# A change to a kernel

A Trainium2 kernel in Tile. Each change is traced through the code before it is run; then its result is given, and at the end why.

## The inputs

From the reference program:

~~~python
D_MODEL = 1024
BATCH = 1
SEQ = 1024
DEPTH = 1
DEC_BATCH = 8
DEC_SEQ = 4
PAST_LEN = 8192
PAGE_SIZE = 128
M_HEADS = 4
M_DK = D_MODEL // 8
M_DV = D_MODEL // 8
M_WIDTH = M_HEADS * M_DV
M_CHUNK = 128
A_HEADS = 8
A_KV_HEADS = 2
A_GROUP = A_HEADS // A_KV_HEADS
A_HEAD_DIM = 64
A_WIDTH = A_HEADS * A_HEAD_DIM
A_KV_WIDTH = A_KV_HEADS * A_HEAD_DIM
WINDOW = 128
ROT_DIM = A_HEAD_DIM // 4
ROPE_THETA = 500000.0
NORM_EPS = 1e-6
IN_SIZES = (M_HEADS * M_DK, M_HEADS * M_DK, M_WIDTH, M_HEADS, M_HEADS, M_WIDTH, M_WIDTH,
            A_WIDTH, A_KV_WIDTH, A_KV_WIDTH, A_WIDTH, D_MODEL, D_MODEL)
IN_COLS = sum(IN_SIZES)
kernel_name = 'hybrid_mlstm_swa_sink_step'
_drawn_inputs = setup_inputs
def setup_inputs(seed: int = 0) -> dict:
    key = jax.random.key(seed)
    ks = jax.random.split(key, 24)
    f32 = jnp.float32
    cw = min(WINDOW, PAST_LEN)
    nrm = lambda k, shape, s: jax.random.normal(k, shape, f32) * s
    b_f = jnp.linspace(3.0, 6.0, M_HEADS, dtype=f32)[None, :] + nrm(ks[17], (DEPTH, M_HEADS), 0.1)
    return {
        'x_prompt': nrm(ks[0], (BATCH, SEQ, D_MODEL), 1.0),
        'x_sample': nrm(ks[1], (DEC_BATCH, DEC_SEQ, D_MODEL), 1.0),
        'state_C': nrm(ks[2], (DEPTH, DEC_BATCH, M_HEADS, M_DK, M_DV), 1.0),
        'state_n': nrm(ks[3], (DEPTH, DEC_BATCH, M_HEADS, M_DK), 1.0),
        'state_m': jax.random.uniform(ks[4], (DEPTH, DEC_BATCH, M_HEADS), f32, 0.0, 2.0),
        'cache_k': nrm(ks[5], (DEPTH, DEC_BATCH, cw, A_KV_HEADS, A_HEAD_DIM), 1.0),
        'cache_v': nrm(ks[6], (DEPTH, DEC_BATCH, cw, A_KV_HEADS, A_HEAD_DIM), 1.0),
        'c_prompt': nrm(ks[7], (BATCH, D_MODEL), 1.0),
        'c_sample': nrm(ks[8], (DEC_BATCH, D_MODEL), 1.0),
        'w_ada': nrm(ks[9], (DEPTH, D_MODEL, 3 * D_MODEL), 0.5 * D_MODEL ** -0.5),
        'b_ada': nrm(ks[10], (DEPTH, 3 * D_MODEL), 0.02),
        'g_norm': 1.0 + nrm(ks[11], (DEPTH, D_MODEL), 0.02),
        'w_in': nrm(ks[12], (DEPTH, D_MODEL, IN_COLS), D_MODEL ** -0.5),
        'b_igate': nrm(ks[13], (DEPTH, M_HEADS), 0.1) - 1.0,
        'b_fgate': b_f,
        'g_mnorm': 1.0 + nrm(ks[14], (DEPTH, M_WIDTH), 0.02),
        'sinks': nrm(ks[15], (DEPTH, A_HEADS), 1.0),
        'w_m_out': nrm(ks[16], (DEPTH, M_WIDTH, D_MODEL), M_WIDTH ** -0.5),
        'w_a_out': nrm(ks[18], (DEPTH, A_WIDTH, D_MODEL), A_WIDTH ** -0.5),
        'w_out': nrm(ks[19], (DEPTH, D_MODEL, D_MODEL), D_MODEL ** -0.5),
        'g_final': 1.0 + nrm(ks[20], (D_MODEL,), 0.02),
    }
def setup_inputs(seed=0):
    import zlib
    import numpy as np
    out = dict(_drawn_inputs(seed))
    spreads = {}
    factors = {}
    for name, (base, spread) in spreads.items():
        noise = np.random.default_rng([zlib.crc32(name.encode()), seed]).standard_normal(out[name].shape)
        drawn = base * np.exp(spread * noise) if base else spread * noise
        out[name] = __import__('jax').numpy.asarray(drawn.astype(out[name].dtype))
    for name, factor in factors.items():
        out[name] = (out[name] * factor).astype(out[name].dtype)
    return out
~~~

## The kernel

This version passes the check below. Parts that the changes do not touch are left out, as marked.

~~~python
from contextlib import ExitStack
import numpy as np
import concourse.bacc as bacc
import concourse.bass as bass
import concourse.tile as tile
from concourse import mybir
from concourse.bass_utils import run_bass_kernel_spmd
F32 = mybir.dt.float32
F32R = mybir.dt.float32r
I32 = mybir.dt.int32
BF16 = mybir.dt.bfloat16
AF = mybir.ActivationFunctionType
ALU = mybir.AluOpType
AX = mybir.AxisListType
PSUM = bass.MemoryType.PSUM
DRAM = bass.MemoryType.DRAM
D = 1024
SEQ = 1024
NB = 8
NT = 4
NS = NB * NT
T = SEQ + NS
NH = 4
PAST = 8192
WIN = 128
EPS = 1e-6
NEG = -1e30
KT = D // 128
PIECES = ((0, 384), (384, 384), (768, 288))
GROUPS = ((0, 1, 2), (3, 4, 5), (6, 7))
C_ID, C_S9, C_TRI, C_CM, C_AM, C_TS, C_CS, C_RS, C_S32, C_BM = 0, 128, 137, 265, 393, 649, 681, 713, 745, 777
C_END = 785
def shape_constants():
# ... lines 34 to 41 left out
    s = np.arange(NS)
    ok = (s[:, None] // NT == s[None] // NT) & (s[:, None] <= s[None])
    c[:NS, C_TS:C_TS + NS] = ok
    c[:NS, C_CS:C_CS + NS] = np.where(ok, 0, NEG)
    c[:NH, C_RS:C_RS + NS] = np.where(s % NT == 0, NEG, 0)[None]
    for r in range(9):
        c[r::32, C_S9 + r] = 1
    for r in range(NS):
        c[r::32, C_S32 + r] = 1
    c[:NS, C_BM:C_BM + NB] = s[:, None] // NT == np.arange(NB)[None]
    inv = (f(500000.0) ** (-np.arange(0, 16, 2, dtype=f) / f(16))).astype(f)
    pos = np.concatenate([np.arange(SEQ), PAST + s % NT]).astype(f)
    ang = (pos[None, :] * inv[:, None]).astype(f)
    cs, sn = np.cos(ang).astype(f), np.sin(ang).astype(f)
# ... lines 56 to 62 left out
    r = np.arange(128)
    t = r % NT
    sm = np.full((128, 2, WIN + NS), NEG, f)
    for u in range(2):
        b = u * 4 + r // 32
        sm[:, u, :WIN] = np.where(np.arange(WIN)[None] > t[:, None], 0, NEG)
        sm[:, u, WIN:] = np.where((s[None] // NT == b[:, None]) & (s[None] % NT <= t[:, None]), 0, NEG)
    return c, rope, sm
def job_columns():
    o = np.cumsum([0, 512, 512, 512, 4, 4, 512, 512, 512, 128, 128, 512, 1024])
    mq, mk, mv, mi, mf, mo, mz, aq, ak, av, az, gm, ga = (int(v) for v in o)
    i = np.arange(128)
    pair = lambda g: (i // 64 * 4 + g) * 64 + i % 64
    cols = {("ak", 0): ak + i, ("av", 0): av + i}
    for g in range(4):
# ... lines 78 to 82 left out
    for d in range(KT):
        cols["ga", d] = ga + d * 128 + i
        cols["gm", d] = gm + d * 128 + i
    return cols, np.arange(mi, mi + 8), np.concatenate([pair(g) for g in range(4)])
JOBS = {n: i for i, n in enumerate(job_columns()[0])}
class Side:
    def __init__(self, limits):
        self.now = 0.0
        self.streams = {n: {"max": m, "gap": g, "wait": [], "live": [], "next": 0.0} for n, (m, g) in limits.items()}
    def add(self, stream, gen):
        self.streams[stream]["wait"].append(gen)
    def step(self, st, item):
        try:
            item[1] = self.now + next(item[0])
        except StopIteration:
            st["live"].remove(item)
    def tick(self):
        for st in self.streams.values():
            if st["wait"] and len(st["live"]) < st["max"] and self.now >= st["next"]:
                st["live"].append([st["wait"].pop(0), self.now])
                st["next"] = self.now + st["gap"]
            for item in list(st["live"]):
                if self.now >= item[1]:
                    self.step(st, item)
                    break
    def finish(self, *names):
        for n in names:
            st = self.streams[n]
            while st["wait"] or st["live"]:
                if not st["live"]:
                    st["live"].append([st["wait"].pop(0), self.now])
                item = st["live"][0]
                self.now = max(self.now, item[1])
                self.step(st, item)
def body(tc, a):
    nc = tc.nc
    with ExitStack() as ctx:
        cp = ctx.enter_context(tc.tile_pool(name="cp", bufs=1))
        sp = ctx.enter_context(tc.tile_pool(name="sp", bufs=1))
        ps = ctx.enter_context(tc.tile_pool(name="ps", bufs=1, space=PSUM))
        dp = ctx.enter_context(tc.tile_pool(name="dp", bufs=1, space=DRAM))
        def pg(shape, name):
            return ps.tile(shape, F32, tag="g", bufs=2, name=name)
        def pa(shape, name):
            return ps.tile(shape, F32, tag="a", bufs=2, name=name)
        def pb(shape, name):
            return ps.tile(shape, F32, tag="b", bufs=2, name=name)
        def po(shape, name):
            return ps.tile(shape, F32, tag="o", bufs=2, name=name)
        def zt(shape, name, dt=F32):
            return sp.tile(shape, dt, tag="z", bufs=20, name=name)
        def ht(shape, name, dt=F32):
            return sp.tile(shape, dt, tag="half", bufs=7, name=name)
        def sm(shape, name, bufs=3, dt=F32):
            return sp.tile(shape, dt, tag=name, bufs=bufs, name=name)
        V, S, G = nc.vector, nc.scalar, nc.gpsimd
        dma = nc.sync.dma_start
        side = Side({"m": (1, 0.0), "a": (2, 6.0), "x": (1, 0.0)})
        last_pe = [None]
        def in_order(ins):
            i = getattr(ins, "ins", ins)
            if last_pe[0] is not None:
                tc.add_manual_dep(i, last_pe[0].name, mybir.DependencyInfo(
                    mybir.DependencyClass.NoSync, mybir.DependencyReason.DATA), reason="order of the products")
            last_pe[0] = i
        def mm(out, lhsT, rhs, start, stop, share=1):
            n = int(np.prod(rhs.shape[1:]))
            side.now += max(n, 250) / 2400 if rhs.dtype == F32R else max(n * 4 // share, 128) / 2400
            in_order(nc.tensor.matmul(out, lhsT, rhs, start=start, stop=stop))
        def tr(out, in_, idn):
            side.now += 0.11
            in_order(nc.tensor.transpose(out, in_, idn))
        def recip_sqrt(v, shape, name):
            yi = sm(shape, name + "_y", 2)
            w = sm(shape, name + "_w", 2)
            V.tensor_scalar(yi.bitcast(I32), v.bitcast(I32), 1, None, op0=ALU.logical_shift_right)
            V.tensor_scalar(yi.bitcast(I32), yi.bitcast(I32), -1, 0x5F3759DF, op0=ALU.mult, op1=ALU.add)
            V.tensor_scalar(v, v, -0.5, None, op0=ALU.mult)
            for _ in range(3):
                V.tensor_tensor(w, yi, yi, op=ALU.mult)
                V.tensor_tensor(w, w, v, op=ALU.mult)
                V.scalar_tensor_tensor(yi, w, 1.5, yi, op0=ALU.add, op1=ALU.mult)
            return yi
        cst = cp.tile([128, C_END], F32, name="cst")
        dma(cst[:, :C_TRI], a["cst"][:, :C_TRI])
        ident = cst[:, C_ID:C_ID + 128]
        tri = cst[:, C_TRI:C_TRI + 128]
        cmask = cst[:, C_CM:C_CM + 128]
        amask = cst[:, C_AM:C_AM + 256]
        ones = tri[:1]
        cT = ht([128, KT, 9], "cT")
        dma(cT, a["cT"])
        vec = cp.tile([128, 36], F32, name="vec")
        dma(vec, a["vec"])
        gmn, bada, gnorm = vec[:, 0:4], vec[:, 4:28], vec[:, 28:36]
        def load_x(p):
            kn = 2 if p < 2 else 3
            ts = []
            for k in range(0, KT, kn):
                m = min(kn, KT - k)
                t = zt([128, m, PIECES[p][1]], f"x{p}_{k}")
                dma(t, a[f"xT{p}"][:, k:k + m])
                ts += [t[:, i] for i in range(m)]
            return ts
        xT = [load_x(p) for p in range(3)]
        ct = ht([128, KT, 9], "ct")
        S.activation(ct, cT, AF.Tanh, scale=0.5)
        V.scalar_tensor_tensor(ct, ct, 1.0, cT, op0=ALU.add, op1=ALU.mult)
        c32 = cp.tile([128, KT, 32], F32, name="c32")
        V.memset(c32, 0.0)
        V.tensor_scalar(c32[:, :, 0:9], ct, 0.5, None, op0=ALU.mult)
        def ada_load(chunk, name):
            raws = []
            for kk in range(KT // 2):
                raw = zt([128, 2, 512], f"adar_{name}{kk}")
                dma(raw, a["w_ada"][chunk, :, 2 * kk:2 * kk + 2])
                raws.append(raw)
            return raws
        def ada_chunk(raws, name, done):
            acc = pb([128, 512], f"ada_{name}")
            for k in range(KT):
                j = 32 * (k % 4)
                mm(acc[j:j + 32], c32[:, k], raws[k // 2][:, k % 2], start=(k < 4), stop=(k >= 4))
                yield 1.0
            mS = ht([128, 512], f"adas_{name}")
            S.copy(mS, acc)
            yield 2.5
            tp = pb([128, 4, 9], f"adat_{name}")
            for j in range(4):
                mm(tp[:, j], mS[:, j * 128:(j + 1) * 128], cst[:, C_S9:C_S9 + 9], start=True, stop=True)
            done(tp)
        A = cp.tile([128, KT, 9], F32, name="A")
        B = cp.tile([128, KT, 9], F32, name="B")
        gateT = cp.tile([128, KT, 9], F32, name="gateT")
        b1 = cp.tile([128, KT], F32, name="b1")
        V.tensor_scalar(b1, bada[:, 8:16], 1.0, None, op0=ALU.add)
        V.tensor_scalar(gmn, gmn, 0.5, None, op0=ALU.mult)
        def bc9(v, j):
            return v[:, 4 * j:4 * j + 4].unsqueeze(2).to_broadcast((128, 4, 9))
        def scale_done(j):
            def f(tp):
                o = A[:, 4 * j:4 * j + 4]
                V.tensor_tensor(o, tp, bc9(b1, j), op=ALU.add)
                V.tensor_tensor(o, o, bc9(gnorm, j), op=ALU.mult)
            return f
        def shift_done(j):
            return lambda tp: V.tensor_tensor(B[:, 4 * j:4 * j + 4], tp, bc9(bada[:, 0:8], j), op=ALU.add)
        def gate_done(j):
            return lambda tp: V.tensor_tensor(gateT[:, 4 * j:4 * j + 4], tp, bc9(bada[:, 16:24], j), op=ALU.add)
        hh = sp.tile([128, KT, T], F32R, tag="hh", bufs=1, name="hh")
        hl = sp.tile([128, KT, T], F32R, tag="hl", bufs=1, name="hl")
        one = cp.tile([128, 128], F32, name="one")
        V.memset(one, 1.0)
        def x_sq(p):
            c0, n = PIECES[p]
            acc = po([128, 384], f"xs{p}")
            for k in range(KT):
                sq = ht([128, 384], "xsq")
                S.activation(sq[:, :n], xT[p][k], AF.Square)
                j = 32 * (k % 4)
                mm(acc[j:j + 32, :n], one[:, 0:32], sq[:, :n], start=(k < 4), stop=(k >= 4))
            sums = ht([128, 384], "xsum")
            S.copy(sums[:, :n], acc[:, :n])
            return sums
        def x_rs(ps_, sums):
            blocks = [(p, i, min(128, PIECES[p][1] - i * 128)) for p in ps_ for i in range(3)]
            nb = len(blocks)
            cols = pg([128, nb], f"xc{ps_[0]}")
            for j, (p, i, m) in enumerate(blocks):
                mm(cols[:m, j:j + 1], sums[p][:, i * 128:i * 128 + m], cst[:, C_S9:C_S9 + 1], start=True, stop=True)
            ssq = cp.tile([128, nb], F32, name=f"ssq{nb}")
            if m < 128:
                V.memset(ssq[:, nb - 1:nb], 1.0)
                V.tensor_scalar(ssq[:m, nb - 1:nb], cols[:m, nb - 1:nb], 1.0 / D, EPS, op0=ALU.mult, op1=ALU.add)
            full = nb - (m < 128)
            V.tensor_scalar(ssq[:, :full], cols[:, :full], 1.0 / D, EPS, op0=ALU.mult, op1=ALU.add)
            rs = recip_sqrt(ssq, [128, nb], f"xr{nb}")
            dgs = {p: ht([128, 384], f"xdg{p}") for p in ps_}
            for j, (p, i, m) in enumerate(blocks):
                V.tensor_scalar(dgs[p][:m, i * 128:i * 128 + m], ident[:m, :m], rs[:m, j:j + 1], None, op0=ALU.mult)
            return dgs
        def x_rows(p, dg):
            rows = (pa, pa, pg)[p]([128, 384], f"xb{p}")
            for i in range(3):
                m = min(128, PIECES[p][1] - i * 128)
                c = slice(i * 128, i * 128 + m)
                mm(rows[:, c], one[:m], dg[:m, c], start=True, stop=True)
            return rows
        def x_mul(p, rows, ks):
            for k in ks:
                V.tensor_tensor(xT[p][k], xT[p][k], rows[:, :PIECES[p][1]], op=ALU.mult)
        def h_part(k, p):
            c0, n = PIECES[p]
            m = n if p < 2 else 256
            x = xT[p][k]
            S.activation(x[:, :m], x[:, :m], AF.Identity, bias=B[:, k, 0:1], scale=A[:, k, 0:1])
            if p == 2:
                xv = x[:, 256:288].rearrange("p (b t) -> p b t", t=NT)
                bb = lambda m: m[:, k, 1:9].unsqueeze(2).to_broadcast((128, NB, NT))
                V.tensor_tensor(xv, xv, bb(A), op=ALU.mult)
                V.tensor_tensor(xv, xv, bb(B), op=ALU.add)
            V.tensor_copy(hh[:, k, c0:c0 + n], x)
            V.tensor_tensor(hl[:, k, c0:c0 + n], x, hh[:, k, c0:c0 + n].bitcast(F32), op=ALU.subtract)
        def weights(src, kn, name):
            raw = sp.tile([128, kn, 128], F32, tag="wr", bufs=2, name="wr_" + name)
            dma(raw, src)
            return raw, kn, name
        def split_weights(raw, kn, name, eng):
            lo = sp.tile([128, kn, 128], F32R, tag="wl", bufs=2, name="wl_" + name)
            hi = sp.tile([128, kn, 128], F32R, tag="wh", bufs=2, name="wh_" + name)
            S.copy(hi, raw)
            eng.tensor_tensor(lo, raw, hi.bitcast(F32), op=ALU.subtract)
            return hi, lo
        banks = [pg]
        def piece(w, rh, rl, kn, name, p, evac):
            wh, wl = w
            c0, n = PIECES[p]
            banks.append(banks.pop(0))
            acc = banks[-1]([128, 384], f"g_{name}{p}")
            o = acc[:, :n]
# ... lines 303 to 309 left out
            side.tick()
        h_hi = lambda k, c0, n: hh[:, k, c0:c0 + n]
        h_lo = lambda k, c0, n: hl[:, k, c0:c0 + n]
        ready, loaded = {}, {}
        def preload(n):
            if n[0] in ("w_mo", "w_ao"):
                loaded[n] = weights(a[n[0]][n[1]], 4, f"{n[0]}{n[1]}")
            else:
                loaded[n] = weights(a["w1"][JOBS[n]], KT, f"{n[0]}{n[1]}")
        def prefetch(n, eng=V):
            if n is not None and n not in ready:
                if n not in loaded:
                    preload(n)
                ready[n] = split_weights(*loaded.pop(n), eng)
        order = []
        def job_part(n, p, evac, rh=h_hi, rl=h_lo, kn=KT):
            piece(ready[n], rh, rl, kn, f"{n[0]}{n[1]}", p, evac)
        def job(n, evac, rh=h_hi, rl=h_lo, kn=KT):
            prefetch(n)
            i = order.index(n)
            prefetch(order[i + 1] if i + 1 < len(order) else None)
            for p in range(3):
                job_part(n, p, evac, rh, rl, kn)
            del ready[n]
        def gate_load():
            w = ht([128, KT, 32], "wg")
            G.memset(w, 0.0)
            dma(w[:, :, 0:8], a["wg"])
            bias = cp.tile([128, 8], F32, name="gbias")
            dma(bias[:, 0:4], a["b_igate"].to_broadcast((128, 4)))
            dma(bias[:, 4:8], a["b_fgate"].to_broadcast((128, 4)))
            return w, bias
        def gate_piece(w, zg, p):
            c0, n = PIECES[p]
            acc = pg([128, 384], f"gg{p}")
            for k in range(KT):
                j = 32 * (k % 4)
                mm(acc[j:j + 32, :n], w[:, k], xT[p][k], start=(k < 4), stop=(k >= 4))
            S.copy(zg[:, c0:c0 + n], acc[:, :n])
        st = {}
        def gates(zg, bias):
            gp = pb([128, 9, 8], "gp")
            for c in range(9):
                n = 128 if c < 8 else NS
                mm(gp[:n, c], zg[:, c * 128:c * 128 + n], cst[:, C_S9:C_S9 + 8], start=True, stop=True)
            ig = cp.tile([128, 36], F32, name="ig")
            x = cp.tile([128, 36], F32, name="fx")
            for t, o in ((ig, 0), (x, 4)):
                V.memset(t, 0.0)
                V.tensor_tensor(t[:, 0:32].rearrange("p (h c) -> p h c", c=8),
                                gp[:, 0:8, o:o + 4].rearrange("p c h -> p h c"),
                                bias[:, o:o + 4].unsqueeze(2).to_broadcast((128, 4, 8)), op=ALU.add)
                V.tensor_tensor(t[:NS, 32:36], gp[:NS, 8, o:o + 4], bias[:NS, o:o + 4], op=ALU.add)
            e = cp.tile([128, 36], F32, name="fe")
            S.activation(e, x, AF.Abs)
            S.activation(e, e, AF.Exp, scale=-1.0)
            r = cp.tile([128, 36], F32, name="fr")
            q = cp.tile([128, 36], F32, name="fq")
            lf = cp.tile([128, 36], F32, name="lf")
# ... lines 369 to 382 left out
            an = cp.tile([128, 36], F32, name="an")
# ... lines 384 to 395 left out
            aTs = cp.tile([NH, NS], F32, name="aTs")
            bTs = cp.tile([NH, NS], F32, name="bTs")
# ... lines 398 to 407 left out
            row = cp.tile([1, 64], F32, name="row")
            V.tensor_copy(row, rp[:1, 0:64])
            am, bl = row[:, 0:32], row[:, 32:64]
            d0 = cp.tile([1, 32], F32, name="d0")
            d1 = cp.tile([1, 32], F32, name="d1")
# ... lines 413 to 418 left out
            mn = cp.tile([1, 32], F32, name="mn")
            V.tensor_tensor_scan(mn, d0, d1, 0.0, ALU.add, ALU.max)
            dma(a["m_p"], mn.rearrange("p (h c) -> p h c", c=8)[:, :, 7])
            mr = cp.tile([1, 64], F32, name="mr")
# ... lines 423 to 430 left out
            bcs = cp.tile([128, 65], F32, name="bcs")
# ... lines 432 to 436 left out
            nmd = dp.tile([32, 128], F32, name="nmd")
            wid = dp.tile([32, 128], F32, name="wid")
            dma(nmd, nm)
            dma(wid, wi)
            wend = cp.tile([128, 32], F32, name="wend")
            V.tensor_tensor(wend, an[:, 0:32], bcs[:, 0:32], op=ALU.subtract)
            S.activation(wend, wend, AF.Exp)
            dec = cp.tile([128, 32], F32, name="dec")
# ... lines 445 to 451 left out
            fl = cp.tile([128, 32], F32, name="fl")
            V.tensor_copy(fl, fp[:, 0:32])
            m0 = cp.tile([NH, NB], F32, name="m0")
            dma(m0, a["m0T"])
            cms = cp.tile([NH, NS], F32, name="cms")
# ... lines 457 to 460 left out
            sx = cp.tile([NH, 3, NS], F32, name="sx")
# ... lines 462 to 467 left out
            mle = cp.tile([NH, NS], F32, name="mle")
# ... lines 469 to 472 left out
            sxd = dp.tile([NH, 3, NS], F32, name="sxd")
            dma(sxd, sx)
            sxb = cp.tile([128, NH, 3, NS], F32, name="sxb")
# ... lines 476 to 480 left out
            fls = cp.tile([NS, 8], F32, name="fls")
            V.tensor_copy(fls, fq[:NS, 0:8])
            wes = cp.tile([NS, 4], F32, name="wes")
# ... lines 484 to 486 left out
        at = {}
        shuf = [8, 9, 10, 11, 12, 13, 14, 15, 0, 1, 2, 3, 4, 5, 6, 7] + list(range(16, 32))
        def attention_begin():
# ... lines 490 to 494 left out
            at["sink"] = cp.tile([128, 2, 4], F32, name="sink")
            dma(at["sink"], a["sinks"].to_broadcast((128, 8)).rearrange("p (k g) -> p k g", g=4))
            at["qpad"] = cp.tile([128, NB, 2, 4, NT], F32, name="qpad")
            G.memset(at["qpad"], 0.0)
            at["kTs"] = cp.tile([128, NS], F32, name="kTs")
            at["vns"] = cp.tile([NS, 128], F32, name="vns")
            at["kns"] = cp.tile([NS, 128], F32, name="kns")
        def rope(x, c0, n, dst):
            t = ht([128, 384], "ropet")[:, :n]
            V.stream_shuffle(t, x, shuf)
            V.tensor_tensor(t, t, at["sin"][:, c0:c0 + n], op=ALU.mult)
            G.tensor_tensor(x, x, at["cos"][:, c0:c0 + n], op=ALU.mult)
            m = min(n, SEQ - c0)
            V.tensor_tensor(dst[:, c0:c0 + m], x[:, :m], t[:, :m], op=ALU.add)
            return t
        half_rows = slice(0, 64), slice(64, 128)
        def ev_ak(p, acc, c0, n):
            k = ht([128, 384], "kr")[:, :n]
            S.copy(k, acc[:, :n])
            t = rope(k, c0, n, at["k"])
            if p == 2:
                V.tensor_tensor(at["kTs"], k[:, 256:288], t[:, 256:288], op=ALU.add)
        def ev_av(p, acc, c0, n):
            if p == 0:
                at["vT"] = zt([128, T], "vT")
            V.tensor_copy(at["vT"][:, c0:c0 + n], acc[:, :n])
        def kv_turn():
            kT, kTs, vT, vn, kns, vns = (at.pop(n) if n == "vT" else at[n] for n in ("k", "kTs", "vT", "vn", "kns", "vns"))
            for u in range(2):
                tp = pb([128, 4, 128], f"vtp{u}")
                for j in range(4):
                    tr(tp[:, j], vT[:, (u * 4 + j) * 128:(u * 4 + j + 1) * 128], ident)
                S.copy(vn[:, u * 4:u * 4 + 4], tp)
                yield 6.0
            tp = pb([128, 3, 128], "kvtp")
            tr(tp[:, 0], kT[:, SEQ - 128:SEQ], ident)
            tr(tp[:NS, 1], kTs, ident)
            tr(tp[:NS, 2], vT[:, SEQ:T], ident)
            kl = ht([128, 128], "kl")
            V.tensor_copy(kl, tp[:, 0])
            V.tensor_copy(kns, tp[:NS, 1])
            V.tensor_copy(vns, tp[:NS, 2])
            dma(a["k_p"], kl)
            dma(a["v_p"], vn[:, 7])
            dma(a["k_s"][0:124], a["cache_k"][4:128])
            dma(a["v_s"][0:124], a["cache_v"][4:128])
            dma(a["k_s"][124:128].rearrange("t b e -> b t e"), kns)
            dma(a["v_s"][124:128].rearrange("t b e -> b t e"), vns)
# ... lines 543 to 598 left out
            def ev_q(p, acc, c0, n):
                q = ht([128, 384], "aq")[:, :n]
                S.activation(q, acc[:, :n], AF.Copy, scale=0.125)
                t = rope(q, c0, n, qT)
                if p == 2:
                    v3 = lambda x, r: x[r, 256:288].rearrange("p (b t) -> p b t", t=NT)
                    for kv, r in enumerate(half_rows):
                        V.tensor_tensor(at["qpad"][r, :, kv, g], v3(q, r), v3(t, r), op=ALU.add)
            def ev_z(p, acc, c0, n):
                t = ht([128, 384], "zt")
                S.activation(t[:, :n], acc[:, :n], AF.Tanh, scale=0.5)
                V.scalar_tensor_tensor(s[:, c0:c0 + n], t[:, :n], 1.0, acc[:, :n], op0=ALU.add, op1=ALU.mult)
# ... lines 611 to 615 left out
        def sample_attention():
# ... lines 617 to 619 left out
            sinkr = cp.tile([128, 1], F32, name="sinkr")
# ... lines 621 to 640 left out
            mx = cp.tile([128, 2], F32, name="mxs")
# ... lines 642 to 644 left out
            nmx = cp.tile([128, 4], F32, name="nmxs")
            V.tensor_scalar(nmx[:, 0:2], mx, -1.0, None, op0=ALU.mult)
            V.tensor_scalar(nmx[:, 2:4], nmx[:, 0:2], sinkr, None, op0=ALU.add)
            den = cp.tile([128, 2], F32, name="dens")
# ... lines 649 to 675 left out
        qs = cp.tile([128, NH, NS], F32, name="qs")
        ks = cp.tile([128, NH, NS], F32, name="ks")
        vs = cp.tile([128, NH, NS], F32, name="vs")
        def factors(dot, fl_, ssq, shape, name):
            den = sm(shape, name + "den", 2)
            V.scalar_tensor_tensor(den, dot, -1.0, dot, op0=ALU.mult, op1=ALU.max)
            V.tensor_tensor(den, den, fl_, op=ALU.max)
            V.reciprocal(den, den)
            v = sm(shape, name + "v", 2)
            V.tensor_tensor(v, den, den, op=ALU.mult)
            V.tensor_tensor(v, v, ssq, op=ALU.mult)
            V.tensor_scalar(v, v, 1.0 / 128, EPS, op0=ALU.mult, op1=ALU.add)
            r = recip_sqrt(v, shape, name + "r")
            V.tensor_tensor(den, den, r, op=ALU.mult)
            return den
        def head_jobs(h):
            q = zt([128, SEQ], f"mq{h}")
            k = zt([128, SEQ], f"mk{h}")
            v = zt([128, SEQ], f"mv{h}")
            def keep(dst, smp, scale, eng):
                def ev(p, acc, c0, n):
                    m = n if p < 2 else 256
                    for o, i in ((dst[:, c0:c0 + m], acc[:, :m]),) + (((smp[:, h], acc[:, 256:288]),) if p == 2 else ()):
                        if eng == "v":
                            V.tensor_copy(o, i)
                        else:
                            S.activation(o, i, AF.Copy, scale=scale)
                return ev
# ... lines 704 to 707 left out
            def ev_o(p, acc, c0, n):
                S.activation(gt[:, c0:c0 + n], acc[:, :n], AF.Tanh, scale=0.5)
            def ev_z(p, acc, c0, n):
                t = ht([128, 384], "mzt")
                S.activation(t[:, :n], acc[:, :n], AF.Tanh, scale=0.5)
                V.scalar_tensor_tensor(t[:, :n], t[:, :n], 1.0, acc[:, :n], op0=ALU.add, op1=ALU.mult)
                go = gt[:, c0:c0 + n]
                V.scalar_tensor_tensor(go, go, 1.0, t[:, :n], op0=ALU.add, op1=ALU.mult)
# ... lines 716 to 720 left out
        def head(h, q, k, v, gt):
            an, wend, dec, fl = st["an"], st["wend"], st["dec"], st["fl"]
            C = [None]
# ... lines 724 to 752 left out
            def stage_b(p):
# ... lines 754 to 756 left out
                S_ = pa([128, 3, 128], f"S{h}_{p}")
# ... lines 758 to 792 left out
            def stage_d(p):
                cs = GROUPS[p]
                m = len(cs)
                c0, w = cs[0] * 128, m * 128
                ns = w_.pop(p)
                ty = pb([128, 3, 128], f"ty{h}_{p}")
                for i in range(m):
                    tr(ty[:, i], ns[:, i, 0:128], ident)
                V.scalar_tensor_tensor(gt[:, c0:c0 + w], ty[:, :m].rearrange("p c e -> p (c e)"), gmn[:, h:h + 1],
                                       gt[:, c0:c0 + w], op0=ALU.mult, op1=ALU.mult)
            for fn, p, lag in ((stage_a, 0, 6.0), (stage_b, 0, 6.5), (stage_c, 0, 0.5), (stage_a, 1, 9.0),
                               (stage_b, 1, 2.0), (stage_d, 0, 1.0), (stage_c, 1, 2.0), (stage_a, 2, 7.0),
                               (stage_b, 2, 2.5), (stage_d, 1, 3.0), (stage_c, 2, 11.0), (stage_d, 2, 3.0)):
                fn(p)
                yield lag
            dma(a["C_p"][h], C[0][:, 0:128])
            dma(a["n_p"][:, h:h + 1], C[0][:, 128:129])
        def sample_head(h):
# ... lines 811 to 813 left out
            vn, et = z2[:, 0:129], z2[:, 129:161]
            Cs = zt([128, NB, 129], f"Cs{h}")
            dma(Cs[:, :, 0:128], a["state_C"][h])
            dma(Cs[:, :, 128], a["state_n"][:, h])
            tk = pb([128, 2, 128], f"stk{h}")
            tr(tk[:NS, 0], ks[:, h], ident)
            tr(tk[:NS, 1], vs[:, h], ident)
            S.copy(kn[0:32], tk[:NS, 0])
            S.copy(kn[32:64], tk[:NS, 0])
# ... lines 823 to 825 left out
            S_ = pa([128, NS], f"sS{h}")
            mm(S_[:NS], ks[:, h], qs[:, h], start=True, stop=True)
            V.tensor_tensor(et, sxb[:NS, h, 0], cst[:NS, C_CS:C_CS + NS], op=ALU.add)
            S.activation(et, et, AF.Exp, bias=an[:NS, 32 + h:33 + h])
            V.tensor_tensor(et, et, S_[:NS], op=ALU.mult)
            qd = ht([128, 8, 36], "qd")
            G.memset(qd, 0.0)
            v3 = lambda t: t.rearrange("p (b t) -> p b t", t=NT)
            V.tensor_tensor(qd[:, :, 0:NT], v3(qs[:, h]), v3(sxb[:, h, 1]), op=ALU.mult)
            qf = qd.rearrange("p b r -> p (b r)")
            wm = sm([NS, NB], "wm", 2)
            V.tensor_scalar(wm, cst[:NS, C_BM:C_BM + NB], wes[:, h:h + 1], None, op0=ALU.mult)
            vf = zt([NS, NB, 129], f"vf{h}")
            V.tensor_tensor(vf, vn.unsqueeze(1).to_broadcast((NS, NB, 129)),
                            wm.unsqueeze(2).to_broadcast((NS, NB, 129)), op=ALU.mult)
            vm = zt([96, NB, 129], f"vm{h}", F32R)
            S.copy(vm[0:32], vf)
            V.tensor_tensor(vm[32:64], vf, vm[0:32].bitcast(F32), op=ALU.subtract)
            V.tensor_copy(vm[64:96], vf)
            yield 9.0
            num = po([128, 129], f"sn{h}")
            for b in range(NB):
                j = b % 4 * 32
                mm(num[j:j + 32], qf[:, b * NS:(b + 1) * NS], Cs[:, b], start=(b < 4), stop=(b >= 4 and j > 0))
            mm(num[:NS], et, vn, start=False, stop=True)
            ns4 = ht([128, 129], "sns4")
            S.copy(ns4, num)
            G.tensor_tensor(Cs, Cs, sxb[:, h, 2, 0:NB].unsqueeze(2).to_broadcast((128, NB, 129)), op=ALU.mult)
            yield 0.0
            Cf, vmf = Cs.rearrange("p b e -> p (b e)"), vm.rearrange("p b e -> p (b e)")
            for b0 in range(0, 1032, 344):
                up = pa([128, 344], f"sU{h}_{b0}")
                mm(up, kn, vmf[:, b0:b0 + 344], start=True, stop=True)
                V.tensor_tensor(Cf[:, b0:b0 + 344], Cf[:, b0:b0 + 344], up, op=ALU.add)
                yield 3.0
            dma(a["C_s"][h], Cs[:, :, 0:128])
            dma(a["n_s"][:, h], Cs[:, :, 128])
            tot = po([128, 129], f"st{h}")
            mm(tot[:NS], cst[:, C_S32:C_S32 + NS], ns4, start=True, stop=True)
            ns = ht([NS, 129], "sns")
            S.copy(ns, tot[:NS])
# ... lines 867 to 870 left out
            V.tensor_scalar(ns[:, 0:128], ns[:, 0:128], f, None, op0=ALU.mult)
            yield 13.0
            ty = pb([128, NS], f"sty{h}")
            tr(ty, ns[:, 0:128], ident[:NS, :NS])
            ys = ym[h][:, SEQ:T]
            V.scalar_tensor_tensor(ys, ty, gmn[:, h:h + 1], ys, op0=ALU.mult, op1=ALU.mult)
        def split(y, name):
            his, los = [], []
            for k in range(4):
                hi = zt([128, T], f"{name}h{k}", F32R)
                lo = zt([128, T], f"{name}l{k}", F32R)
                S.copy(hi, y[k])
                V.tensor_tensor(lo, y[k], hi.bitcast(F32), op=ALU.subtract)
                his.append(hi)
                los.append(lo)
                y[k] = None
            return his, los
        u = [None] * KT
        ts = {}
        def gate_job(gname, d):
            ts[gname, d] = tt = []
            def ev(p, acc, c0, n):
                t = ht([128, 384], f"{gname}t{d}_{p}")
                S.activation(t[:, :n], acc[:, :n], AF.Tanh, scale=0.5)
                tt.append(t)
            job((gname, d), ev)
        def att_out(d, y):
            u[d] = zt([128, T], f"u{d}")
            tt = ts.pop(("ga", d))
            job(("w_ao", d), lambda p, acc, c0, n: V.scalar_tensor_tensor(
                u[d][:, c0:c0 + n], tt[p][:, :n], 1.0, acc[:, :n], op0=ALU.add, op1=ALU.mult),
                lambda k, c0, n: y[0][k][:, c0:c0 + n], lambda k, c0, n: y[1][k][:, c0:c0 + n], 4)
        def mem_out(d, y):
            tt = ts.pop(("gm", d))
            def ev(p, acc, c0, n):
                t, us = tt[p][:, :n], u[d][:, c0:c0 + n]
                V.scalar_tensor_tensor(t, t, 1.0, acc[:, :n], op0=ALU.add, op1=ALU.mult)
                (G if d > 5 else V).tensor_tensor(us, us, t, op=ALU.add)
            job(("w_mo", d), ev, lambda k, c0, n: y[0][k][:, c0:c0 + n], lambda k, c0, n: y[1][k][:, c0:c0 + n], 4)
        order += [("ak", 0), ("av", 0)]
        for h in range(NH):
            order += [(n, h) for n in ("aq", "az", "mq", "mk", "mv", "mo", "mz")]
        for gn, wn in (("ga", "w_ao"), ("gm", "w_mo")):
            for d in range(KT - 2):
                order += [(gn, d), (wn, d)]
            order += [(gn, KT - 2), (gn, KT - 1), (wn, KT - 2), (wn, KT - 1)]
        def run(gen):
            for _ in gen:
                pass
        steps = lambda g, n: [next(g, None) for _ in range(n)]
        def pair(ks, p, accs):
            c0, n = PIECES[p]
            for k in ks:
                for job_, acc in zip(order[:2], accs):
                    wh, wl = ready[job_]
                    o = acc[:, :n]
                    mm(o, wh[:, k], h_hi(k, c0, n), start=(k == 0), stop=False)
                    mm(o, wh[:, k], h_lo(k, c0, n), start=False, stop=False)
                    mm(o, wl[:, k], h_hi(k, c0, n), start=False, stop=(k == KT - 1))
        def pair_end(p, accs):
            c0, n = PIECES[p]
            ev_ak(p, accs[0], c0, n)
            ev_av(p, accs[1], c0, n)
        half = range(4), range(4, KT)
        sc0 = ada_chunk(ada_load(2, "sc0"), "sc0", scale_done(0))
        sh0 = ada_chunk(ada_load(0, "sh0"), "sh0", shift_done(0))
        preload(order[0])
        preload(order[1])
        sc1 = ada_chunk(ada_load(3, "sc1"), "sc1", scale_done(1))
        sh1 = ada_chunk(ada_load(1, "sh1"), "sh1", shift_done(1))
        sums = {0: x_sq(0)}
        dgs = x_rs((0,), sums)
        sums[1] = x_sq(1)
        rows = {0: x_rows(0, dgs[0])}
        x_mul(0, rows[0], range(KT))
        sums[2] = x_sq(2)
        dgs.update(x_rs((1, 2), sums))
        steps(sc0, 9)
        for p in (1, 2):
            rows[p] = x_rows(p, dgs[p])
        x_mul(1, rows[1], half[0])
        run(sc0)
        x_mul(2, rows[2], half[0])
        prefetch(order[0], G)
        run(sh0)
        acc = [(pg([128, 384], "g_ak0"), pg([128, 384], "g_av0")),
               (po([128, 384], "g_ak1"), pa([128, 384], "g_av1")),
               (pa([128, 384], "g_ak2"), po([128, 384], "g_av2"))]
        for k in half[0]:
            h_part(k, 0)
            if k == 0:
                prefetch(order[1])
        pair(half[0], 0, acc[0])
        for k in half[0]:
            h_part(k, 1)
        x_mul(1, rows[1], half[1])
        steps(sc1, 9)
        pair(half[0], 1, acc[1])
        for k in half[0]:
            h_part(k, 2)
        run(sc1)
        steps(sh1, 9)
        x_mul(2, rows[2], half[1])
        pair((0, 1), 2, acc[2])
        run(sh1)
        pair((2, 3), 2, acc[2])
        attention_begin()
        wg, gbias = gate_load()
        preload(order[2])
        dma(cst[:, C_TRI:], a["cst"][:, C_TRI:])
        for p in range(3):
            for k in half[1]:
                h_part(k, p)
            if p == 1:
                prefetch(order[2])
            if p:
                pair_end(p - 1, acc[p - 1])
            pair(half[1], p, acc[p])
        pair_end(2, acc[2])
        zg = zt([128, T], "zg")
        for p in range(3):
            gate_piece(wg, zg, p)
        side.add("m", gates(zg, gbias))
        side.add("a", kv_turn())
        gbs = []
        def gate_rows():
            gbs.append(zt([128, D], "gbc", F32))
            gbs.append(zt([128, D], "gsb", F32))
            for k in range(KT):
                lp = ht([128, 160], "glp")
                V.tensor_copy(lp[:, 0:128], gateT[:, k, 0:1].to_broadcast((128, 128)))
                V.tensor_copy(lp[:, 128:160].rearrange("p (b t) -> p b t", t=NT),
                              gateT[:, k, 1:9].unsqueeze(2).to_broadcast((128, NB, NT)))
                yield 8.0
                gp = pb([128, 256], f"gbp{k}")
                mm(gp[:, 0:128], lp[:, 0:128], ident, start=True, stop=True)
                mm(gp[:NS, 128:256], lp[:, 128:160], ident, start=True, stop=True)
                S.activation(gbs[0][:, k * 128:(k + 1) * 128], gp[:, 0:128], AF.Copy, scale=0.25)
                S.activation(gbs[1][:NS, k * 128:(k + 1) * 128], gp[:NS, 128:256], AF.Copy, scale=0.25)
                yield 6.0
        def ada_gate():
            for j in range(2):
                raws = ada_load(4 + j, f"ga{j}")
                yield 10.5
                yield from ada_chunk(raws, f"ga{j}", gate_done(j))
        for h in range(NH):
            if h == 1:
                side.add("x", ada_gate())
            queries(h)
            if h == NH - 1:
                side.add("a", sample_attention())
            head_jobs(h)
        yax = ymx = None
        for n, d in order[2 + 7 * NH:2 + 7 * NH + 2 * KT]:
            if n == "ga":
                gate_job("ga", d)
            else:
                if d == 0:
                    side.finish("a", "x")
                    yax = split(ya, "ya")
                att_out(d, yax)
        rest = order[2 + 7 * NH + 2 * KT:]
        for n, d in rest[:-2]:
            if n == "gm":
                gate_job("gm", d)
            else:
# ... lines 1037 to 1043 left out
        side.finish("x")
        gbc, gsb = gbs
        for n in rest[-2:]:
            prefetch(n)
        wo_h = sp.tile([128, KT, D], F32R, tag="hh", bufs=1, name="wo_h")
        wo_l = sp.tile([128, KT, D], F32R, tag="hl", bufs=1, name="wo_l")
        for k in range(KT):
            raw = zt([128, D], f"wo{k}") if k % 2 else sp.tile([128, D], F32, tag="wr", bufs=2, name=f"wo{k}")
# ... lines 1052 to 1054 left out
        for n, d in rest[-2:]:
            mem_out(d, ymx)
        gf = zt([128, D], "gf", F32)
        dma(gf, a["g_final"].to_broadcast((128, D)))
        def residual(tb, n):
            xb = zt([128, D], f"xr{tb}", F32)
            dma(xb[:n], a["x_prompt"][tb * 128:tb * 128 + 128] if tb < 8 else a["x_sample"])
            return xb
        def add_part(xb, src, gb, n, cf, ss):
            t = ht([128, 512], "fot")[:n, :cf.stop - cf.start]
            V.tensor_tensor(t, src, gb[:n, cf], op=ALU.mult)
            V.tensor_tensor(xb[:n, cf], xb[:n, cf], t, op=ALU.add)
            jk = ht([128, 512], "fjk", BF16)
            S.activation(jk[:n, :cf.stop - cf.start], xb[:n, cf], AF.Square, accum_out=ss)
        def last_norm(tb, xb, n, ss, parts):
# ... lines 1070 to 1075 left out
            yo = a["y_p"][tb * 128:tb * 128 + 128] if tb < 8 else a["y_s"]
            lo, hi = slice(0, 512), slice(512, D)
            if tb == 7:
                V.tensor_tensor(xb[:n, lo], xb[:n, lo], gf[:n, lo], op=ALU.mult)
                S.activation(xb[:n, lo], xb[:n, lo], AF.Copy, scale=r)
            else:
                V.scalar_tensor_tensor(xb[:n, lo], xb[:n, lo], r, gf[:n, lo], op0=ALU.mult, op1=ALU.mult)
# ... lines 1083 to 1085 left out
        def sample_rows():
            xb = residual(8, NS)
            acc = [po([128, 512], f"fo8_{f}") for f in range(2)]
            for kq in range(0, KT, 4):
                raws = []
                for k in range(kq, kq + 4):
                    raws.append(zt([128, D], f"wos{k}"))
                    dma(raws[-1], a["w_out"][k * 128:(k + 1) * 128])
                yield
                for f in range(2):
                    for j in range(4):
                        mm(acc[f][32 * j:32 * j + 32], u[kq + j][:, SEQ:T], raws[j][:, f * 512:f * 512 + 512],
                           start=(kq == 0), stop=(kq > 0))
            ss = sm([128, 3], "fss", 2)
            for f in range(2):
                t = ht([128, 512], "fo8s")[:NS]
                S.copy(t, acc[f][0:32])
                for j in (32, 64, 96):
                    V.tensor_tensor(t, acc[f][j:j + 32], t, op=ALU.add)
                add_part(xb, t, gsb, NS, slice(f * 512, f * 512 + 512), ss[:NS, f:f + 1])
            last_norm(8, xb, NS, ss, (0, 1))
        rows8 = sample_rows()
        for tb in range(8):
# ... lines 1109 to 1112 left out
            uh = sp.tile([128, KT, 128], F32R, tag="wh", bufs=2, name=f"uh{tb}")
            ul = sp.tile([128, KT, 128], F32R, tag="wl", bufs=2, name=f"ul{tb}")
# ... lines 1115 to 1120 left out
            for f, (p0, pn) in enumerate(parts):
                cf = slice(p0, p0 + pn)
                acc = pg([128, 512], f"fo{tb}_{f}")
                o = acc[:, :pn]
                for k in range(KT):
                    mm(o, uh[:, k], wo_h[:, k, cf], start=(k == 0), stop=False)
                    mm(o, uh[:, k], wo_l[:, k, cf], start=False, stop=False)
                    mm(o, ul[:, k], wo_h[:, k, cf], start=False, stop=(k == KT - 1))
                add_part(xb, o, gbc, 128, cf, ss[:, f:f + 1])
            last_norm(tb, xb, 128, ss, parts)
OUTS = {
    "y_p": (SEQ, D), "y_s": (NS, D), "C_p": (NH, 128, 128), "n_p": (128, NH), "m_p": (1, NH),
    "k_p": (128, 128), "v_p": (128, 128), "C_s": (NH, 128, NB, 128), "n_s": (128, NH, NB), "m_s": (NH, NB),
    "k_s": (128, NB, 128), "v_s": (128, NB, 128),
}
def lay_out(i):
    f = np.ascontiguousarray
    cols, gcols, arows = job_columns()
    w = np.asarray(i["w_in"])[0]
    tiles = lambda m, kn: m.reshape(kn, 128, -1, 128).transpose(2, 1, 0, 3)
    cst, rope, smask = shape_constants()
    c = np.concatenate([np.asarray(i["c_prompt"]), np.asarray(i["c_sample"])])
    sinks = np.asarray(i["sinks"])[0]
    r = np.arange(128)
    x = np.concatenate([np.asarray(i["x_prompt"])[0], np.asarray(i["x_sample"]).reshape(NS, D)])
    xt = x.T.reshape(8, 128, T).transpose(1, 0, 2)
    d = {
        "xT0": xt[:, :, 0:384], "xT1": xt[:, :, 384:768], "xT2": xt[:, :, 768:T],
        "cst": cst, "rope": rope, "smask": smask,
        "vec": np.concatenate([np.asarray(i["g_mnorm"])[0].reshape(4, 128).T,
                               np.asarray(i["b_ada"])[0].reshape(24, 128).T,
                               np.asarray(i["g_norm"])[0].reshape(8, 128).T], 1),
        "cT": c.T.reshape(8, 128, 9).transpose(1, 0, 2),
        "x_prompt": np.asarray(i["x_prompt"])[0], "x_sample": np.asarray(i["x_sample"]).reshape(NS, D),
        "w_ada": np.asarray(i["w_ada"])[0].reshape(8, 128, 6, 512).transpose(2, 1, 0, 3),
        "w1": tiles(w[:, np.concatenate(list(cols.values()))], 8),
        "wg": w[:, gcols].reshape(8, 128, 8).transpose(1, 0, 2),
        "w_ao": tiles(np.asarray(i["w_a_out"])[0][arows], 4),
        "w_mo": tiles(np.asarray(i["w_m_out"])[0], 4),
        "w_out": np.asarray(i["w_out"])[0],
        "b_igate": np.asarray(i["b_igate"]), "b_fgate": np.asarray(i["b_fgate"]),
        "sinks": np.asarray(i["sinks"]), "sink_rows": sinks[r % 32 // 4][:, None],
        "g_final": np.asarray(i["g_final"])[None],
        "m0T": np.asarray(i["state_m"])[0].T,
        "state_C": np.asarray(i["state_C"])[0].transpose(1, 2, 0, 3),
        "state_n": np.asarray(i["state_n"])[0].transpose(2, 1, 0),
        "cache_k": np.asarray(i["cache_k"])[0].reshape(NB, 128, 128).transpose(1, 0, 2),
        "cache_v": np.asarray(i["cache_v"])[0].reshape(NB, 128, 128).transpose(1, 0, 2),
    }
    return {k: f(v) for k, v in d.items()}
def build(d):
    nc = bacc.Bacc("TRN2", target_bir_lowering=False, num_devices=1)
    aps = {}
    for k, v in d.items():
        aps[k] = nc.dram_tensor(k, v.shape, mybir.dt.from_np(v.dtype), kind="ExternalInput").ap()
    for k, s in OUTS.items():
        aps[k] = nc.dram_tensor(k, s, F32, kind="ExternalOutput").ap()
    with tile.TileContext(nc) as tc:
        body(tc, aps)
    return nc
def unpack(r):
    kv = lambda t: np.ascontiguousarray(t.transpose(1, 0, 2)).reshape(1, NB, 128, 2, 64)
    f = np.ascontiguousarray
    return (
        r["y_p"].reshape(1, SEQ, D), r["y_s"].reshape(NB, NT, D),
        r["C_p"].reshape(1, 1, NH, 128, 128), f(r["n_p"].T).reshape(1, 1, NH, 128), r["m_p"].reshape(1, 1, NH),
        r["k_p"].reshape(1, 1, 128, 2, 64), r["v_p"].reshape(1, 1, 128, 2, 64),
        f(r["C_s"].transpose(2, 0, 1, 3))[None], f(r["n_s"].transpose(2, 1, 0))[None], f(r["m_s"].T)[None],
        kv(r["k_s"]), kv(r["v_s"]),
    )
def kernel(**inputs):
    d = lay_out(inputs)
    nc = build(d)
    r = run_bass_kernel_spmd(nc, [d], core_ids=[0])
    return unpack(r.results[0])
~~~

## The check

Each version is built for the chip and then run in the instruction-level simulator with its race detector on. The run must end, and the outputs must be finite and agree with the reference within bounds. A version can fail by a data race, a semaphore race, a deadlock, NaN or inf, wrong values, a read of memory that it has not written, or a refusal by the build. The simulator fills memory that was never written with NaN and refuses most reads of bytes that still belong to an earlier tile. Tile gives a tile its slot at its first write; tiles of one tag take their slots in the order in which the code first writes them, while other ready work may be reordered; a deadlock over slots is found when the kernel is built. The race detector takes semaphore waits and drains, with what follows from them, as order. Queue order serves between TensorE's matmuls and transposes, except in the row-tile case below; on another engine it does not order a compute instruction's write after an earlier compute instruction's read, whatever the distance. It also counts as data races, when nothing orders them, two engines on one PSUM bank and 32-partition quadrant, reads included; two matmuls from different row tiles of one tiling mode into one bank and quadrant; and two Pool instructions in which different Q7 cores both read or both write the same 16 partitions, the cores being counted from each operand's start partition. A wait on an engine's compute instruction covers its earlier compute instructions. Most reads of SBUF or PSUM bytes last written under another tensor's name are refused, padding included.

## Change 1, to the kernel above

~~~diff
--- before.py
+++ after.py
@@ -172,9 +172,9 @@
         ones = tri[:1]
         cT = ht([128, KT, 9], "cT")
         dma(cT, a["cT"])
-        vec = cp.tile([128, 36], F32, name="vec")
+        vec = cp.tile([128, 28], F32, name="vec")
         dma(vec, a["vec"])
-        gmn, bada, gnorm = vec[:, 0:4], vec[:, 4:28], vec[:, 28:36]
+        gmn, bada, gnorm = vec[:, 0:4], vec[:, 4:20], vec[:, 20:28]
         def load_x(p):
             kn = 2 if p < 2 else 3
             ts = []
@@ -198,22 +198,24 @@
                 dma(raw, a["w_ada"][chunk, :, 2 * kk:2 * kk + 2])
                 raws.append(raw)
             return raws
-        def ada_chunk(raws, name, done):
+        def ada_rows(raws, name, mS):
             acc = pb([128, 512], f"ada_{name}")
-            for k in range(KT):
-                j = 32 * (k % 4)
-                mm(acc[j:j + 32], c32[:, k], raws[k // 2][:, k % 2], start=(k < 4), stop=(k >= 4))
-                yield 1.0
-            mS = ht([128, 512], f"adas_{name}")
+            for k0 in (0, 4):
+                for k in range(k0, k0 + 4):
+                    j = 32 * (k % 4)
+                    mm(acc[j:j + 32], c32[:, k], raws[k // 2][:, k % 2], start=(k < 4), stop=(k >= 4), share=4)
+                yield 2.0
             S.copy(mS, acc)
             yield 2.5
+        def ada_chunk(raws, name, done):
+            mS = ht([128, 512], f"adas_{name}")
+            yield from ada_rows(raws, name, mS)
             tp = pb([128, 4, 9], f"adat_{name}")
             for j in range(4):
                 mm(tp[:, j], mS[:, j * 128:(j + 1) * 128], cst[:, C_S9:C_S9 + 9], start=True, stop=True)
             done(tp)
         A = cp.tile([128, KT, 9], F32, name="A")
         B = cp.tile([128, KT, 9], F32, name="B")
-        gateT = cp.tile([128, KT, 9], F32, name="gateT")
         b1 = cp.tile([128, KT], F32, name="b1")
         V.tensor_scalar(b1, bada[:, 8:16], 1.0, None, op0=ALU.add)
         V.tensor_scalar(gmn, gmn, 0.5, None, op0=ALU.mult)
@@ -227,8 +229,6 @@
             return f
         def shift_done(j):
             return lambda tp: V.tensor_tensor(B[:, 4 * j:4 * j + 4], tp, bc9(bada[:, 0:8], j), op=ALU.add)
-        def gate_done(j):
-            return lambda tp: V.tensor_tensor(gateT[:, 4 * j:4 * j + 4], tp, bc9(bada[:, 16:24], j), op=ALU.add)
         hh = sp.tile([128, KT, T], F32R, tag="hh", bufs=1, name="hh")
         hl = sp.tile([128, KT, T], F32R, tag="hl", bufs=1, name="hl")
         one = cp.tile([128, 128], F32, name="one")
@@ -945,7 +945,7 @@
         x_mul(0, rows[0], range(KT))
         sums[2] = x_sq(2)
         dgs.update(x_rs((1, 2), sums))
-        steps(sc0, 9)
+        steps(sc0, 3)
         for p in (1, 2):
             rows[p] = x_rows(p, dgs[p])
         x_mul(1, rows[1], half[0])
@@ -964,12 +964,12 @@
         for k in half[0]:
             h_part(k, 1)
         x_mul(1, rows[1], half[1])
-        steps(sc1, 9)
+        steps(sc1, 3)
         pair(half[0], 1, acc[1])
         for k in half[0]:
             h_part(k, 2)
         run(sc1)
-        steps(sh1, 9)
+        steps(sh1, 3)
         x_mul(2, rows[2], half[1])
         pair((0, 1), 2, acc[2])
         run(sh1)
@@ -992,27 +992,36 @@
             gate_piece(wg, zg, p)
         side.add("m", gates(zg, gbias))
         side.add("a", kv_turn())
-        gbs = []
+        gbs, gate_sums = [], []
         def gate_rows():
-            gbs.append(zt([128, D], "gbc", F32))
-            gbs.append(zt([128, D], "gsb", F32))
-            for k in range(KT):
-                lp = ht([128, 160], "glp")
-                V.tensor_copy(lp[:, 0:128], gateT[:, k, 0:1].to_broadcast((128, 128)))
-                V.tensor_copy(lp[:, 128:160].rearrange("p (b t) -> p b t", t=NT),
-                              gateT[:, k, 1:9].unsqueeze(2).to_broadcast((128, NB, NT)))
-                yield 8.0
-                gp = pb([128, 256], f"gbp{k}")
-                mm(gp[:, 0:128], lp[:, 0:128], ident, start=True, stop=True)
-                mm(gp[:NS, 128:256], lp[:, 128:160], ident, start=True, stop=True)
-                S.activation(gbs[0][:, k * 128:(k + 1) * 128], gp[:, 0:128], AF.Copy, scale=0.25)
-                S.activation(gbs[1][:NS, k * 128:(k + 1) * 128], gp[:NS, 128:256], AF.Copy, scale=0.25)
-                yield 6.0
+            pick = cp.tile([128, 160], F32, name="pick")
+            s9 = cst[:, C_S9:C_S9 + 9]
+            V.tensor_copy(pick[:, 0:128], s9[:, 0:1].to_broadcast((128, 128)))
+            V.tensor_copy(pick[:, 128:160].rearrange("p (b t) -> p b t", t=NT),
+                          s9[:, 1:9].unsqueeze(2).to_broadcast((128, NB, NT)))
+            sums = [ht([128, 512], f"gs{j}") for j in range(2)]
+            for t, src in zip(sums, gate_sums):
+                dma(t, src)
+            for name, n, c in (("gbc", 128, slice(0, 128)), ("gsb", NS, slice(128, 160))):
+                gb = zt([128, D], name, F32)
+                gbs.append(gb)
+                dma(gb[:n], a["b_gate"].to_broadcast((n, D)))
+                V.tensor_scalar(gb[:n], gb[:n], 0.25, None, op0=ALU.mult)
+                yield 4.0
+                for j in range(2):
+                    o = gb[:n, j * 512:(j + 1) * 512]
+                    gp = pb([128, 512], f"{name}{j}")
+                    mm(gp[:n], pick[:, c], sums[j], start=True, stop=True)
+                    V.scalar_tensor_tensor(o, gp[:n], 0.25, o, op0=ALU.mult, op1=ALU.add)
+                    yield 4.0
         def ada_gate():
             for j in range(2):
                 raws = ada_load(4 + j, f"ga{j}")
                 yield 10.5
-                yield from ada_chunk(raws, f"ga{j}", gate_done(j))
+                mS = ht([128, 512], f"adas_ga{j}")
+                yield from ada_rows(raws, f"ga{j}", mS)
+                gate_sums.append(dp.tile([128, 512], F32, name=f"gsum{j}"))
+                dma(gate_sums[j], mS)
         for h in range(NH):
             if h == 1:
                 side.add("x", ada_gate())
@@ -1148,10 +1157,11 @@
         "xT0": xt[:, :, 0:384], "xT1": xt[:, :, 384:768], "xT2": xt[:, :, 768:T],
         "cst": cst, "rope": rope, "smask": smask,
         "vec": np.concatenate([np.asarray(i["g_mnorm"])[0].reshape(4, 128).T,
-                               np.asarray(i["b_ada"])[0].reshape(24, 128).T,
+                               np.asarray(i["b_ada"])[0, :2 * D].reshape(16, 128).T,
                                np.asarray(i["g_norm"])[0].reshape(8, 128).T], 1),
         "cT": c.T.reshape(8, 128, 9).transpose(1, 0, 2),
         "x_prompt": np.asarray(i["x_prompt"])[0], "x_sample": np.asarray(i["x_sample"]).reshape(NS, D),
+        "b_gate": np.asarray(i["b_ada"])[:, 2 * D:],
         "w_ada": np.asarray(i["w_ada"])[0].reshape(8, 128, 6, 512).transpose(2, 1, 0, 3),
         "w1": tiles(w[:, np.concatenate(list(cols.values()))], 8),
         "wg": w[:, gcols].reshape(8, 128, 8).transpose(1, 0, 2),
~~~

### Trace

**Step 1. The hunks in order.**
- `vec` goes from [128, 36] to [128, 28]; `bada` becomes columns 4:20 and `gnorm` 20:28.
- `ada_chunk` splits: `ada_rows` does the products and the copy with 3 yields instead of 9, and `mS` (tag `half`) comes from the caller. `share=4` enters `mm`.
- `gateT` and `gate_done` go.
- Three `steps(..., 9)` become `steps(..., 3)`.
- `gate_rows` is rewritten: `pick` (pool `cp`), two `half` tiles `gs0`, `gs1`, two `z` tiles, four PSUM tiles of tag `b`.
- `ada_gate` stores `mS` into DRAM tiles `gsum0`, `gsum1`.
- `lay_out` trims `vec` and adds `b_gate`.

**Step 2. Does `vec` still line up?** The host concatenates 4 columns of `g_mnorm`, 16 of `b_ada[0, :2 * D]` and 8 of `g_norm`, which makes 28. `bada[:, 0:8]` is the shift bias and `bada[:, 8:16]` the scale bias, both inside 16 columns. The only printed use of `bada[:, 16:24]` was `gate_done`, which is removed. The layout agrees.

**Step 3. Do the step counts leave each generator where it was?** Old: eight yields of 1.0, then one after `S.copy(mS, acc)`, so 9 calls stop just after the copy. New: call 1 issues k=0..3, call 2 issues k=4..7, call 3 does the copy and yields 2.5. Three calls stop at the same place; `run` then does the four `tp` products and `done(tp)`. `mS` is created earlier, but its slot is taken at the `S.copy`, as before.

**Step 4. Are the accumulated rows still right?** For k=0, j=0 the product goes to `acc[0:32]` with start; k=3 goes to `acc[96:128]` with start; k=4 returns to `acc[0:32]` without start; k=7 ends at `acc[96:128]`. The Trainium skill's PSUM page says a first matmul clears the bits of its bank in the quadrants that it writes, so four starts in four quadrants do not disturb one another. All have K=128, so no two row tiles meet. `share=4` changes only `side.now`: 512*4//4 = 512, or 0.21 a product.

**Step 5. Can the changed clock strand a PSUM slot of tag `b`?** There are 2 slots, and `acc` is held across yields; a second holder across a yield plus a third user ahead on PE would block, because `in_order` fixes the PE order. Printed users finish before yielding: in `kv_turn`, `S.copy(vn[:, u * 4:u * 4 + 4], tp)` precedes `yield 6.0`; `sample_head` copies `tk` before its printed yields; `stage_d` consumes `ty` at once. The new `gp` is read by `V.scalar_tensor_tensor` before `yield 4.0`. So `acc` is the only printed holder, now over fewer yields. Parts of `gates`, `head` and `sample_attention` are left out and are not guessed at.

**Step 6. Does `pick` select the right rows?** `c[r::32, C_S9 + r] = 1` means that `s9[p, r]` is 1 where p % 32 == r. `pick[p, 0:128]` is 1 at p = 0, 32, 64, 96. The product `pick[:, 0:128].T @ sums[j]` puts the sum of those four rows in all 128 output rows: the prompt row. Column 128 + 4b + t carries `s9[:, 1 + b]`; output row 0 is batch 0, row 13 is b=3, t=1, and row 31 is b=7, t=3. That is the row order of `x_sample.reshape(NS, D)`. The source columns 128..136 arrive by `dma(cst[:, :C_TRI], ...)` with C_TRI = 137. All 160 columns of `pick` are written before the first product.

**Step 7. Does the gate value agree?** Old: 0.25 * (sum + bias). New: `gb` is the bias times 0.25, then gp * 0.25 + gb. For j=0 columns 0:512 use chunk 4, for j=1 columns 512:1024 use chunk 5, which is `ada_load(4 + j, ...)`. The bias is `b_ada[:, 2 * D:]`, shape [1, 1024], broadcast to (128, 1024) and (32, 1024) in the form already used for `g_final`. `build` declares every key of `d`, so `b_gate` exists. `gbs` receives gbc, then gsb, which fits `gbc, gsb = gbs`; `add_part` reads only `gb[:n]`, with 32 rows for gsb.

**Step 8. Are the operands legal?** `gp` is 512 fp32, one 2 KiB bank. The scalar_tensor_tensor has one PSUM input and one SBUF input, both from partition 0, and its SBUF output is exactly its second input. No GpSimd touches PSUM, and the DMAs run DRAM to SBUF or SBUF to DRAM. `sums[j]` as a bare tile is the same kind of operand as `ns4` in `mm(tot[:NS], ..., ns4, ...)`.

**Step 9. Who writes `gsum0` and `gsum1` before the read?** `dma(gate_sums[j], mS)` covers all of [128, 512], and `mS` is fully written from the four quadrants. The read `dma(t, src)` is another DMA; the skill's DMA page says only the completion semaphore orders such a pair, and the DRAM tile is tracked, so Tile emits that wait. Can both live under `bufs=1`? Explicit names separate tiles: `at["kTs"]`, `at["vns"]` and `at["kns"]` live together in `cp` with one buffer and no plain variable.

Could `zip` see a short list? `side.finish("x")` before `gbc, gsb = gbs` indicates that `gate_rows` is on stream x, whose maximum is 1; `ada_gate` is added at h=1 and finished at `side.finish("a", "x")`. The line that adds `gate_rows` is left out.

**Step 10. Can seven `half` slots deadlock?** `gs0` and `gs1` stay until their gsb products. With one gm job in flight, three `gmt` tiles join: 5 of 7. The worst printed order is gm 6 and gm 7 before either `w_mo`: 6 + 2 = 8, if `gate_rows` were still open. Then the last `gmt` waits for a `gs` slot. Its freeing products come later on PE, yet the gm 7 matmuls need only PSUM, not that tile; PE can pass them, and the `V` operation and `b` slots do not depend on it. The waits form no cycle in the printed lines.

The trips also total about 24 units (two tiles of three 4.0 yields), against 112 before, while one gm plus w_mo pair takes about 16. An early start ends well before gm 6.

**Step 11. `z` and space.** gbc and gsb were both held before and still are; gsb is now written later. `cp` grows by 640 − 288 − 32 = 320 bytes per partition, small; the total cannot be formed with lines left out.

**Step 12. Forecast.** No printed line leads to a failure. The riskiest new access is the read of `gsum` through `dma(t, src)`, closed by `dma(gate_sums[j], mS)` in the preceding generator of stream x and the tracked DRAM tile. The remaining doubt is slot pressure on `half` where the start of `gate_rows` is unseen. The expectation is that the version passes.

Verdict before the run: it passes the check (chance of passing: 86 in 100).

### Result

The version passed the check. It also gave the right result on a Trainium2 chip.

## Why change 1 passed

A near version deadlocked:

~~~text
DeadlockException: Deadlock detected!
Tile wh_w_mo0_6774 (needed by I-6775, InstTensorCopy from kernel.py::293) is waiting for a slot of tag 'wh' of pool 'sp' (bufs=2); all of that tag's slots are held by wh_gm0_6726, wh_w_ao7_6677.
Tile u7_6722 (needed by I-6742, InstTensorScalarPtr from kernel.py::900) is waiting for a slot of tag 'z' of pool 'sp' (bufs=20); all of that tag's slots are held by gsums_1754, mg0_1530, mg1_2730, mg2_3860, mg3_5079, u0_5473, u1_5760, u2_5949, u3_6136, u4_6311, u5_6450, u6_6673, yah0_5457, yah1_5461, yah2_5465, yah3_5469, yal0_5458, yal1_5462, yal2_5466, yal3_5470.
[cut]
~~~

From that version to this one:

~~~diff
--- before.py
+++ after.py
@@ -1000,4 +1000,7 @@
             V.tensor_copy(pick[:, 128:160].rearrange("p (b t) -> p b t", t=NT),
                           s9[:, 1:9].unsqueeze(2).to_broadcast((128, NB, NT)))
+            sums = [ht([128, 512], f"gs{j}") for j in range(2)]
+            for t, src in zip(sums, gate_sums):
+                dma(t, src)
             for name, n, c in (("gbc", 128, slice(0, 128)), ("gsb", NS, slice(128, 160))):
                 gb = zt([128, D], name, F32)
@@ -1009,5 +1012,5 @@
                     o = gb[:n, j * 512:(j + 1) * 512]
                     gp = pb([128, 512], f"{name}{j}")
-                    mm(gp[:n], pick[:, c], gate_sums[j], start=True, stop=True)
+                    mm(gp[:n], pick[:, c], sums[j], start=True, stop=True)
                     V.scalar_tensor_tensor(o, gp[:n], 0.25, o, op0=ALU.mult, op1=ALU.add)
                     yield 4.0
@@ -1015,9 +1018,9 @@
             for j in range(2):
                 raws = ada_load(4 + j, f"ga{j}")
-                if j == 0:
-                    both = zt([128, 2, 512], "gsums")
-                    gate_sums.extend(both[:, i] for i in range(2))
                 yield 10.5
-                yield from ada_rows(raws, f"ga{j}", gate_sums[j])
+                mS = ht([128, 512], f"adas_ga{j}")
+                yield from ada_rows(raws, f"ga{j}", mS)
+                gate_sums.append(dp.tile([128, 512], F32, name=f"gsum{j}"))
+                dma(gate_sums[j], mS)
         for h in range(NH):
             if h == 1:
~~~

The place most likely to break is tag `z` (`bufs=20`) while the attention outputs are formed. `att_out` gives each `u[d]` a slot at its evacuation. The near version's message lists what is held when `u7` needs one: `gsums`, `mg0` to `mg3`, `u0` to `u6`, four `yah` and four `yal`, so 1 + 4 + 7 + 8 = 20.

There `both = zt([128, 2, 512], "gsums")` was written by `ada_gate` during the heads and read by the gate products. `side.finish("a", "x")` ends `ada_gate` before `split(ya, "ya")`, while the `gbs` that `gate_rows` fills are unpacked only after the later `side.finish("x")`. The line that adds `gate_rows` is left out, but the list shows the sums still held at `u7`. The `wh` wait is likely downstream: `wh_w_ao7` stays held because its evacuation into `u7` cannot run.

This version keeps the sums in DRAM: `mS` is a passing `half` tile, `dma(gate_sums[j], mS)` parks it, and `dma(t, src)` brings it back inside `gate_rows`. Without `gsums` the list has 19 entries and `u7` makes 20. The original kernel was protected by `gateT` in pool `cp`. The rule, from the message, is that a tile cannot be written until a slot of its tag is free.

The trace in hindsight. The forecast was right. Steps 9 and 12 came nearest, naming the park in `gsum` and the reload as the new access. What is missing is a count of `z` at `u7`: step 11 says only that gbc and gsb were held before and still are, so the reason the DRAM detour matters was not reached. Recounted and correct: 3 steps for 9, 320 bytes in `cp`, 24 units against 112, and 8 `half` tiles in the worst order. Step 10 rested on the unseen start of `gate_rows` and on the left-out lines of `piece`; step 9 inferred that stream and that names separate tiles. The pass settles the doubts about `half` slots and the two `gsum` tiles for this schedule.

To carry over. When a change keeps an intermediate from an early side generator for a late one, list every tile of its tag alive at the fullest moment in between and compare with `bufs`; here one more `z` tile left no slot for `u7`.
